# A change to a kernel

A Trainium2 kernel in raw Bass. Each change is traced through the code before it is run; then its result is given, and at the end why.

## The inputs

From the reference program:

~~~python
D_MODEL = 1024
BATCH = 1
SEQ = 512
DEPTH = 2
DEC_BATCH = 8
DEC_SEQ = 1
PAST_LEN = 2048
PAGE_SIZE = 128
N_A = DEPTH // 2
N_B = DEPTH - N_A
MIX_W = D_MODEL
MEM_W = D_MODEL // 4
TOK_W = MIX_W - MEM_W
H_A = 6
DH_A = TOK_W // H_A
H_B = 6
DV_B = TOK_W // H_B
DQK_B = DV_B // 2
H_M = 4
DH_M = MEM_W // H_M
N_MEM = 256
CHUNK = 128
Q_BLOCK = 128
N_GROUPS = 4
EXP_PER_GROUP = 4
N_EXPERTS = N_GROUPS * EXP_PER_GROUP
TOP_K_IN_GROUP = 2
D_EXPERT = D_MODEL // 4
ALPHA = (2.0 * DEPTH) ** 0.25
BETA = (8.0 * DEPTH) ** -0.25
LN_EPS = 1e-5
F32 = jnp.float32
A_SPLITS = (TOK_W, TOK_W, TOK_W, TOK_W, H_A, H_A, MEM_W)
B_SPLITS = (2 * H_B * DQK_B, MEM_W)
KV_SPLITS = (2 * H_B * DQK_B, H_B * DV_B)
A_IN = sum(A_SPLITS)
B_IN = sum(B_SPLITS)
KV_W = sum(KV_SPLITS)
kernel_name = 'yoco_mlstm_diffattn_hmoe_step'
~~~

The reference program's inputs, by name, type and shape:

~~~text
x_prompt: float32 [1, 512, 1024]
x_sample: float32 [8, 1, 1024]
mem_prompt: float32 [1, 256, 1024]
cache_mem_k: float32 [2, 8, 256, 4, 64]
cache_mem_v: float32 [2, 8, 256, 4, 64]
state_mlstm_C: float32 [1, 8, 6, 128, 128]
state_mlstm_n: float32 [1, 8, 6, 128]
state_mlstm_m: float32 [1, 8, 6]
cache_k: float32 [160, 128, 2, 6, 64]
cache_v: float32 [160, 128, 6, 128]
page_table: int32 [8, 16]
w_in_a: float32 [1, 1024, 3340]
b_igate: float32 [1, 6]
b_fgate: float32 [1, 6]
w_in_b: float32 [1, 1024, 1024]
lambda_qk: float32 [1, 4, 64]
subln_g: float32 [1, 128]
w_kv_shared: float32 [1024, 1536]
w_mem_kv: float32 [2, 1024, 512]
w_out: float32 [2, 1024, 1024]
ln_mix_g: float32 [2, 1024]
ln_mix_b: float32 [2, 1024]
ln_ffn_g: float32 [2, 1024]
ln_ffn_b: float32 [2, 1024]
w_group: float32 [2, 1024, 4]
b_group: float32 [2, 4]
w_router: float32 [2, 1024, 16]
b_router: float32 [2, 16]
w_e1: float32 [2, 16, 1024, 256]
w_e3: float32 [2, 16, 1024, 256]
w_e2: float32 [2, 16, 256, 1024]
~~~

## The kernel

This version passes the check below. Parts that the changes do not touch are left out, as marked.

~~~python
from contextlib import ExitStack
import numpy as np
import concourse.bass as bass
import concourse.mybir as mybir
F32 = mybir.dt.float32
I32 = mybir.dt.int32
U32 = mybir.dt.uint32
ALU = mybir.AluOpType
ACT = mybir.ActivationFunctionType
AX = mybir.AxisListType
P = 128
D = 1024
KC = D // P
SEQ = 512
NB = 8
TOK = SEQ + NB
HALF = TOK // 2
PT = SEQ // P
NT = PT + 1
# ... lines 20 to 29 left out
LAM_INIT = 0.8 - 0.6 * float(np.exp(-0.3))
NE = 16
NG = 4
# ... lines 33 to 38 stand in the diff
RANKS = ([(r, 4 if r == 0 else 3 if r < 7 else 2) for r in range(NR)],
         [(0, 5), (8, 1), (1, 5), (9, 1), (2, 4), (10, 1), (3, 4), (11, 1), (4, 3), (6, 2), (5, 3), (7, 2)])
CHUNKS = [[CAP // CH] * FIXED + [c for r, c in RANKS[l]] for l in range(2)]
NG = sum(CHUNKS[0]) * CH // P
assert all(sum(c) * CH == NG * P for c in CHUNKS)
ROWS0 = NG * P
ROWS = ROWS0 + OVER * OVR
# ... lines 46 to 48 left out
N_PHYS = 160
RING = 4
SLAB = KC * 512
def rows(t):
    return P if t < PT else NB
ORDER = [PT] + list(range(PT))
CONSTS = {}
def _constants():
    parts = []
    def add(name, a):
        CONSTS[name] = (sum(p.shape[1] for p in parts), a.shape[1])
        parts.append(a.astype(np.float32))
# ... lines 61 to 66 left out
    add("group_of", np.arange(P)[:, None] // 32 == np.arange(4)[None, :])
    row = np.arange(P)[:, None] % 32
    add("memdiag", (row == np.arange(HM * DM)[None, :] // DM) & (row < HM))
    add("diffdiag", (row % H == np.arange(H * P)[None, :] // P) & (row < 2 * H))
    add("map1", (row < H) * 1.0)
    add("map2", (row >= H) * 1.0)
    add("iota4", np.tile(np.arange(4)[None, :], (P, 5 * NT)))
    add("past", np.tile(OVR * np.arange(7)[None, :], (P, 1)))
    places = np.zeros((2, 2, NE))
    for l in range(2):
        begin = CH * (np.cumsum(CHUNKS[l]) - CHUNKS[l])
        for i, chunks in enumerate(CHUNKS[l]):
            at = i if i < FIXED else FIXED + RANKS[l][i - FIXED][0]
            places[l, :, at] = begin[i], CH * chunks
    add("places", np.tile(places.reshape(1, -1), (P, 1)))
    add("iotaov", np.tile(np.arange(OVER)[None, :], (P, 1)))
    valid = np.ones((P, NT, NE))
    valid[NB:, NT - 1] = 0
# ... lines 85 to 93 stand in the diff
    def link(self, eng, ins):
        self.n += 1
        ins.then_inc(self.sem, 1)
        eng.wait_ge(self.sem, self.n)
def build(nc, I, O, stop=None):
    ctx = ExitStack()
    with ctx:
        def sb(name, shape, dt=F32, c=ctx):
# ... lines 102 to 113 stand in the diff
        MEMV = sb("MEMV", [P, 2, MT, NMEM])
        MQ = sb("MQ", [P, MT, TOK])
        WR = sb("WR", [P, 2, KC, 20])
        NOV = sb("NOV", [P, 2], I32)
        SMALL = sb("SMALL", [P, 64])
        PG = sb("PG", [1, 4 * PAGES * 4], I32)
        base = nc.sbuf_base
# ... lines 121 to 127 stand in the diff
        proj_done = sem("proj_done")
        proj_act = sem("proj_act")
        proj_dve = sem("proj_dve")
# ... lines 131 to 157 left out
        XS = nc.dram_tensor("XS", (ROWS, D), F32, kind="Internal").ap()
        YS = nc.dram_tensor("YS", (ROWS, D), F32, kind="Internal").ap()
# ... lines 160 to 166 left out
        wg_in, consts_in, small_in, mem_in, rest_in = (sem_a(n) for n in ("wg_in", "consts_in", "small_in", "mem_in", "rest_in"))
        xs_zero, mk_done, mk_evac = sem_a("xs_zero"), sem_a("mk_done"), sem_a("mk_evac")
# ... lines 169 to 292 left out
        with nc.Block() as block:
            @block.sync
            def _(sp):
# ... lines 296 to 300 left out
                def state(h):
                    if h >= 2:
                        sp.wait_ge(state_out[h % 2], 16 * (h // 2))
                    sp.dma_start(CB[:, h % 2, :, :], I["C"][:, :, h, :].rearrange("b p d -> p b d")).then_inc(state_in[h % 2], 16)
# ... lines 305 to 307 left out
                def maxima(h):
                    sp.dma_start(MB[:, :], MROWS[h:h + 1, :].broadcast_to([P, SEQ])).then_inc(mb_in, 16)
# ... lines 310 to 313 left out
                def values(h):
                    if h > 0:
                        sp.wait_ge(cb_new, h)
                    sp.dma_start(VB[:, :, :].rearrange("p b d -> p (b d)"), VROWS[h:h + 1, :].broadcast_to([P, NB * P])).then_inc(vb_in, 16)
                sp.dma_start(WG[:, :, :], I["w_a"][:, :, 3072:3072 + 2 * H]).then_inc(wg_in, 16)
# ... lines 319 to 325 stand in the diff
                sp.wait_ge(gates_c, 1)
                sp.dma_start(MROWS, ROWM[:, :]).then_inc(row_out, 16)
                sp.wait_ge(row_out, 16)
# ... lines 329 to 333 left out
                weights(5)
                values_back(0)
                values(0)
# ... lines 337 to 343 stand in the diff
                for h in range(H):
                    if h + 1 < H:
                        sp.wait_ge(e_ready, h + 1)
# ... lines 347 to 364 left out
                for c in range(2):
                    sp.dma_start(WOUT0[:, c, :, :], I["w_out"][0][:, :, c * 512:(c + 1) * 512]).then_inc(wout_in, 16)
            @block.tensor
            def _(pe):
# ... lines 369 to 405 left out
                pe.wait_ge(consts_in, 16)
# ... lines 407 to 469 left out
            def _(act):
# ... lines 471 to 483 left out
                act.dma_start(SMALL[:, :], I["small"]).then_inc(small_in, 16)
# ... lines 485 to 500 left out
                for h in range(H):
# ... lines 502 to 504 left out
                    for j in range(PT):
                        last = nc.scalar.activation(KW[:, j, :], PB[7][:, j * P:(j + 1) * P], ACT.Copy, scale=WS[:, j, h:h + 1])
# ... lines 507 to 509 left out
                    nc.scalar.activation(CN[:, h, :], PB[7][:, 0:P + 1], ACT.Copy, scale=QSCALE).then_inc(cn_out, 1)
                    empty(after_num[h][0:2])
                    if h + 1 < H:
# ... lines 513 to 519 stand in the diff
                nc.scalar.activation(MEMKT[:, 0, :, :].rearrange("p a n -> p (a n)"), PB[4][:, :], ACT.Copy).then_inc(mk_evac, 1)
            @block.vector
            def _(dve):
                def link(ins):
                    dve_chain.link(dve, ins)
                ttt, tsc, stt = nc.vector.tensor_tensor, nc.vector.tensor_scalar, nc.vector.scalar_tensor_tensor
# ... lines 526 to 552 left out
                ttt(SR[:, 1, :], IG[:, SEQ:TOK], SLM[:, 1, :], ALU.subtract).then_inc(gates_c, 1)
                empty(first_v[2:])
                dve.wait_ge(consts_in, 16)
# ... lines 556 to 596 left out
                for h in range(H):
# ... lines 598 to 612 left out
                    link(stt(DEN[:, 0, :], DEN[:, 0, :], -1.0, DEN[:, 0, :], ALU.mult, ALU.max))
# ... lines 614 to 617 left out
                    for i in range(PT):
                        last = stt(SO[:, i, h * P:(h + 1) * P], num_of(i)[:, 0:P], DEN[:, 1, i:i + 1], SO[:, i, h * P:(h + 1) * P],
# ... lines 620 to 623 left out
                    empty(after_num[h])
                    dve.wait_ge(qc_ready, h + 1)
                    nc.vector.tensor_copy(SMP[:, h, :, :].rearrange("p a b -> p (a b)"), SMALLS).then_inc(sm_out, 1)
# ... lines 627 to 638 stand in the diff
        cm_in, qm_ready = sem("cm_in"), sem("qm_ready")
        ss_ready, ss_max, ss_exp = sem("ss_ready"), sem("ss_max"), sem("ss_exp")
        st2_ready, st2_out, so_ready, so_diag, sf_ready = (
            sem(n) for n in ("st2_ready", "st2_out", "so_ready", "so_diag", "sf_ready"))
        def memory_attention(l):
            with ExitStack() as st:
                PM = sb(f"PM{l}", [P, 2, PT, NMEM], c=st)
                PMT = sb(f"PMT{l}", [P, 2, MT, SEQ], c=st)
                MX = sb(f"MX{l}", [P, 2, 3, PT], c=st)
                QM = sb(f"QM{l}", [P, MT, NB, 32], c=st)
                CMK = sb(f"CMK{l}", [P, NB, MT, NMEM], c=st)
                CMV = sb(f"CMV{l}", [P, NB, MT, NMEM], c=st)
                PSM = sb(f"PSM{l}", [P, 2, NMEM], c=st)
                PST = sb(f"PST{l}", [P, 2, MT * P], c=st)
                OM = sb(f"OM{l}", [P, 2, NMEM], c=st)
                SX = sb(f"SX{l}", [P, 2, 4], c=st)
# ... lines 655 to 659 left out
                with nc.Block() as block:
                    @block.sync
                    def _(sp):
                        store(sp, O["mem_v"][0].rearrange("(t p) d -> p t d", p=P), MEMV[:, 0, :, :])
                        sp.dma_start(CMK[:, :, :, :], I["cmK"][l]).then_inc(cm_in, 16)
                        sp.dma_start(CMV[:, :, :, :], I["cmV"][l]).then_inc(cm_in, 16)
                        if l == 0:
# ... lines 667 to 670 left out
                            sp.wait_ge(rest_in, 48)
# ... lines 672 to 674 left out
                            sp.dma_start(X[:, 0:PT, :], I["x"].rearrange("(t p) d -> p t d", p=P)).then_inc(xres_in, 16)
                            sp.dma_start(X[0:NB, PT, :], I["xs"]).then_inc(xres_in, 16)
# ... lines 677 to 738 left out
                    def _(act):
# ... lines 740 to 746 left out
                        for hh in range(HM):
# ... lines 748 to 750 left out
                            nc.scalar.activation(PMT[:, hh % 2, 1, :], PB[5][:, :], ACT.Copy).then_inc(mt_out, 1)
# ... lines 752 to 754 left out
                            nc.scalar.activation(CAT[head_rows(hh), H + hh // 2, 0:SEQ], PB[6 + hh % 2][head_rows(hh), :],
                                                 ACT.Copy).then_inc(mo_out, 1)
# ... lines 757 to 761 left out
                    def _(dve):
                        def link(ins):
                            dve_chain.link(dve, ins)
# ... lines 765 to 768 left out
                        ttt, stt = nc.vector.tensor_tensor, nc.vector.scalar_tensor_tensor
# ... lines 770 to 778 left out
                        def sample_heads():
# ... lines 780 to 790 left out
                            ttt(CAT[:, 0:H, SEQ:TOK], acc, rden, ALU.mult).then_inc(smp_done, 1)
# ... lines 792 to 878 left out
        xgt_ready, xgt_out, h_done, s_ready, g_ready, gt_ready, gt_out, y_done, y_out = (
            sem(n) for n in ("xgt_ready", "xgt_out", "h_done", "s_ready", "g_ready", "gt_ready", "gt_out", "y_done", "y_out"))
# ... lines 881 to 884 left out
        xt_flat = XT[:, :, :].rearrange("p k n -> p (k n)")
        XG = cat_flat[:, 0:3 * D].rearrange("p (u d) -> p u d", u=3)
# ... lines 887 to 903 left out
        mem1_w, mem1_x, mem1_ready, mem1_out, mem1_kept = (sem(n) for n in ("mem1_w", "mem1_x", "mem1_ready", "mem1_out", "mem1_kept"))
# ... lines 905 to 907 left out
        def output_and_norm(l):
            with ExitStack() as st:
# ... lines 910 to 917 left out
                with nc.Block() as block:
                    @block.sync
                    def _(sp):
                        for c, name in enumerate(("ln_mix_g", "ln_mix_b")):
                            sp.dma_start(GB[:, c, :], I[name][l:l + 1, :].broadcast_to([P, D])).then_inc(ln_in, 16)
                        for e in (0, 3):
                            load_w13(sp, l, e, e)
                        if l == 0:
                            sp.dma_start(MEMT1[:, :, :], I["memT"]).then_inc(mem1_x, 16)
                            for c in range(2):
                                sp.dma_start(WM1[:, c, :, :], I["w_mem_kv"][1][:, :, 256 * c:256 * c + 256]).then_inc(mem1_w, 16)
# ... lines 929 to 976 left out
                    def _(act):
                        for i, t in enumerate(ORDER):
                            deviation_step(nc, act, t, n0 + i, LNS)
                            if i == NT - 1:
                                act.wait_ge(lgt_ready, 2 * l + 1)
# ... lines 982 to 987 stand in the diff
                    def _(dve):
                        dve_chain.link(dve, nc.vector.memset(LNS[:, :, 16:17], EPS))
                        dve.wait_ge(ln_in, 64 * l + 32)
                        if l == 0:
                            dve.wait_ge(xres_in, 32)
                        for i, t in enumerate(ORDER):
                            dve.wait_ge(mm_ready, m0 + i + 1)
                            r = rows(t)
                            for c in range(2):
                                if t < PT:
                                    last = nc.vector.scalar_tensor_tensor(X[:, t, 512 * c:512 * c + 512], X[:, t, 512 * c:512 * c + 512],
                                                                          ALPHA, PB[2 * (i % 2) + c][:, :], ALU.mult, ALU.add)
                                    continue
                                for j in range(4):
                                    x = X[0:NB, t, 512 * c + j * P:512 * c + (j + 1) * P]
                                    last = nc.vector.scalar_tensor_tensor(x, x, ALPHA, PB[2 * (i % 2) + c][32 * j:32 * j + NB, 0:P], ALU.mult, ALU.add)
                            last.then_inc(mm_used, 1)
                            dve.wait_ge(mm_used, m0 + i + 1)
# ... lines 1006 to 1019 stand in the diff
                if l == 0:
# ... lines 1021 to 1027 stand in the diff
                    if n == 3:
                        pe.wait_ge(mem1_out, 1)
                    for k in range(KC):
# ... lines 1031 to 1054 stand in the diff
                                 start=True, stop=False)
                pe.wait_ge(rk_in, 2 * l + 2)
# ... lines 1057 to 1066 stand in the diff
                            last = nc.tensor.transpose(PB[1][:, (a * MT + t) * P:(a * MT + t + 1) * P], MKN1[:, t, a * P:(a + 1) * P], ident)
                    last.then_inc(mem1_ready, 1)
            def on_act(act):
                if l == 0:
                    for n in range(4):
# ... lines 1072 to 1082 stand in the diff
            def weights_on_act(act):
                act.wait_ge(rt_exp, 2 * l + 1)
                nc.scalar.activation(T4[:, 0, :, :], T4[:, 0, :, :], ACT.Exp).then_inc(rt_exp, 1)
# ... lines 1086 to 1098 stand in the diff
                        nc.gpsimd.indirect_dma_start(XS, bass.IndirectOffsetOnAxis(ap=SLU[0:rows(t), q, t:t + 1], axis=0),
# ... lines 1100 to 1107 stand in the diff
                    dve_chain.link(dve, ins)
                tt, ts, stt, red = nc.vector.tensor_tensor, nc.vector.tensor_scalar, nc.vector.scalar_tensor_tensor, nc.vector.tensor_reduce
                def pick(out, x, m, tmp, first):
                    fours = lambda v: v.rearrange("p (g k) -> p g k", k=4)
                    shape = [P, m.shape[1], 4]
                    link(red(m, fours(x), AX.X, ALU.max))
                    link(tt(fours(tmp), fours(x), m.unsqueeze(2).broadcast_to(shape), ALU.is_equal))
                    link(stt(tmp, tmp, -99.0, const("iota4")[:, 0:4 * m.shape[1]], ALU.mult, ALU.add))
                    link(red(first, fours(tmp), AX.X, ALU.min))
                    link(tt(fours(out), fours(tmp), first.unsqueeze(2).broadcast_to(shape), ALU.is_equal))
                one, two, x4 = O5[:, 0, :], O4[:, 0, :], O4[:, 1, :]
                top, low = M5[:, 0, :], M4[:, 0, :]
                by_tile = lambda v: v.rearrange("p (t e) -> p t e", t=NT)
                extra, upto, start, zero = (OV[:, q, :] for q in range(4))
                square = [P, NR, NR]
                group = by_tile(one)[:, :, 0:4]
                def weigh():
                    tt(T4[:, 0, :, :], LG[:, :, 0:4], by_tile(top)[:, :, 0:1].broadcast_to([P, NT, 4]), ALU.subtract).then_inc(rt_exp, 1)
                    link(tt(T4[:, 1, :, :], by_tile(low), by_tile(top)[:, :, 1:5], ALU.subtract))
                    link(tt(T4[:, 1, :, :], T4[:, 1, :, :], group, ALU.mult))
                    red(SW2[:, 0, :], T4[:, 1, :, :], AX.X, ALU.add).then_inc(rt_done, 1)
                    nc.vector.tensor_copy(NOV[:, l:l + 1], upto[:, NE - 1:NE])
                    of = OVF[:, 0:OVER * NE].rearrange("p (k e) -> p k e", k=OVER)
                    link(tt(of, upto.unsqueeze(1).broadcast_to([P, OVER, NE]), const("iotaov").unsqueeze(2).broadcast_to([P, OVER, NE]), ALU.is_le))
                    link(red(ELF[:, 0:OVER], of, AX.X, ALU.add))
                    link(ts(ELF[:, 0:OVER], ELF[:, 0:OVER], float(NE - 1), None, ALU.min))
                    link(nc.vector.tensor_copy(EL[:, :], ELF[:, 0:OVER]))
                    dve.wait_ge(rt_exp, 2 * l + 2)
                    link(red(SW2[:, 3, :], T4[:, 0, :, :], AX.X, ALU.add))
                    link(nc.vector.reciprocal(SW2[:, 3, :], SW2[:, 3, :]))
                    dve.wait_ge(rt_done, 2 * l + 2)
                    link(ts(SW2[:, 1, :], SW2[:, 0, :], 1.0, None, ALU.add))
                    link(nc.vector.reciprocal(SW2[:, 1, :], SW2[:, 1, :]))
                    link(tt(WT2[:, 0, :], SW2[:, 1, :], SW2[:, 3, :], ALU.mult))
                    tt(WT2[:, 1, :], WT2[:, 0, :], SW2[:, 0, :], ALU.mult).then_inc(routed, 1)
                if rest:
                    return weigh()
# ... lines 1145 to 1150 stand in the diff
                link(last)
                pick(one, LG[:, :, :].rearrange("p t e -> p (t e)"), top, O5[:, 1, :], M5[:, 1, :])
                tt(GHV[:, :, :], group, by_tile(const("valid"))[:, :, 0:4], ALU.mult)
                link(stt(by_tile(x4), by_tile(one)[:, :, 4:20], -1e30, LG[:, :, 4:20], ALU.mult, ALU.add))
                pick(two, x4, low, O4[:, 2, :], M4[:, 1, :])
                for q, hot in enumerate((by_tile(one)[:, :, 4:20], by_tile(two))):
                    last = tt(MS[:, q, :, :].rearrange("p t (g k) -> p t g k", g=4), hot.rearrange("p t (g k) -> p t g k", g=4),
                              GHV[:, :, :].unsqueeze(3).broadcast_to([P, NT, 4, 4]), ALU.mult)
                link(last)
                link(tt(MS[:, 2, :, :], MS[:, 0, :, :], MS[:, 1, :, :], ALU.add))
                red(OTH[:, NT, :], MS[:, 2, :, :].rearrange("p t e -> p e t"), AX.X, ALU.add).then_inc(rk_in, 1)
                for t in range(NT - 1):
                    last = tt(OTH[:, t + 1, :], OTH[:, t, :], MS[:, 2, t, :], ALU.add)
# ... lines 1164 to 1166 left out
                dve.wait_ge(rk_ready, 2 * l + 1)
                rk = PB[3][:, 0:NT * NE].rearrange("p (t e) -> p t e", t=NT)
                count = PB[4][:, 0:NE]
# ... lines 1170 to 1176 stand in the diff
                        places[:, :, FIXED:NE].unsqueeze(2).broadcast_to([P, 2, NR, NR]), ALU.mult))
# ... lines 1178 to 1187 stand in the diff
                link(stt(zero, first_row, -float(ROWS0), cap, ALU.add, ALU.add))
                link(stt(start, start, float(OVR), zero, ALU.mult, ALU.subtract))
                every = [P, NT, NE]
                link(tt(RK[:, 0, :, :], rk, cap.unsqueeze(1).broadcast_to(every), ALU.is_ge))
                link(tt(RK[:, 0, :, :], RK[:, 0, :, :], start.unsqueeze(1).broadcast_to(every), ALU.mult))
                link(tt(RK[:, 0, :, :], rk, RK[:, 0, :, :], ALU.add))
                link(tt(RK[:, 0, :, :], RK[:, 0, :, :], first_row.unsqueeze(1).broadcast_to(every), ALU.add))
                for q in range(2):
                    link(tt(RK[:, 1, :, :], RK[:, 0, :, :], MS[:, q, :, :], ALU.mult))
                    link(red(SW2[:, q, :], RK[:, 1, :, :], AX.X, ALU.add))
                nc.vector.tensor_copy(SLU[:, :, :], SW2[:, 0:2, :]).then_inc(slot_ready, 1)
                dve.wait_ge(slot_ready, l + 1)
                link(tt(SORT[:, 0, :, :], OH[:, :, :].rearrange("p e q -> p q e"), const("iotaov")[:, FIXED:NE].unsqueeze(1).broadcast_to(square), ALU.mult))
                link(red(KEY[:, 0, :], SORT[:, 0, :, :], AX.X, ALU.add))
                nc.vector.tensor_copy(EXP[:, :], KEY[:, 0, :]).then_inc(exp_ready, 1)
            return dict(sp=on_sp, pe=on_pe, act=on_act, weights_act=weights_on_act, pool=on_pool, dve=on_dve)
        def experts(l, R):
# ... lines 1205 to 1211 stand in the diff
            def on_sp(sp):
                def expert_at(i):
                    rank = RANKS[l][i - FIXED][0]
                    return sp.value_load(R["EXP"][0:1, rank:rank + 1], min_val=0, max_val=NE - 1)
                of = {}
                sp.wait_ge(exp_ready, l + 1)
                if l == 0:
                    sp.wait_ge(mem1_ready, 4)
                for i in range(FIXED, NE + 1):
# ... lines 1221 to 1225 left out
                    if i > FIXED:
                        if i - 1 >= WRING:
                            sp.wait_ge(y_done, LAST[l][i - 1 - WRING] + BG + 1)
# ... lines 1229 to 1238 stand in the diff
                        pe.wait_ge(xgt_out, 2 * (g + BG))
                    for k in range(KC):
                        last = nc.tensor.transpose(PB[k // 4][:, (k % 4) * P:(k % 4 + 1) * P], XG[:, g % 3, k * P:(k + 1) * P], ident)
                    last.then_inc(xgt_ready, 1)
# ... lines 1243 to 1285 left out
            def on_act(act, between):
                def rows_in(g):
                    act.dma_start(XG[:, g % 3, :], XS[g * P:(g + 1) * P, :]).then_inc(xg_in[g % 3], 16)
                def turned(g):
                    act.wait_ge(xgt_ready, g + BG + 1)
                    if g + BG >= 2:
                        act.wait_ge(h_done, g + BG - 1)
                    nc.scalar.activation(XGT[:, g % 2, 0:4, :].rearrange("p k n -> p (k n)"), PB[0][:, :], ACT.Copy).then_inc(xgt_out, 1)
                    if PICKED + 3 <= g + 3 < NG:
                        rows_in(g + 3)
                def down(g):
# ... lines 1297 to 1301 left out
                    nc.scalar.activation(YB[g % 2][:, 0:512], PB[5][:, :], ACT.Copy).then_inc(y_out, 1)
                    act.wait_ge(y_out, 2 * (g + BG + 1))
                    act.dma_start(YS[g * P:(g + 1) * P, :], YB[g % 2]).then_inc(y_stored[g % 2], 16)
# ... lines 1305 to 1314 left out
            def on_dve(dve, between):
                def turned(g):
                    dve.wait_ge(xgt_ready, g + BG + 1)
# ... lines 1318 to 1320 left out
                def down(g):
# ... lines 1322 to 1326 left out
                    nc.vector.tensor_copy(YB[g % 2][:, 512:D], PB[6][:, :]).then_inc(y_out, 1)
# ... lines 1328 to 1344 left out
        def extra_tiles(l, R):
            EL = R["EL"]
# ... lines 1347 to 1349 left out
            def number(eng):
                eng.wait_ge(routed, l + 1)
# ... lines 1352 to 1357 left out
            def on_sp(sp):
                def body(k, n):
                    e = sp.value_load(EL[0:1, bass.ds(k, 1)], min_val=0, max_val=NE - 1)
                    sp.wait_ge(ov_y, n + 1)
                    sp.dma_start(W13[:, 0, :, :].rearrange("p k n -> p (k n)"), I["w13f"][l, bass.ds(e, 1)].rearrange("a p n -> (a p) n")).then_inc(ov_w1, 16)
                    sp.dma_start(WD2[:, 0, :, :].rearrange("p k n -> p (k n)"), I["w2f"][l, bass.ds(e, 1)].rearrange("a p n -> (a p) n")).then_inc(ov_w2, 16)
                    sp.dma_start(XO, XS[bass.ds(k * OVR + ROWS0, OVR), :]).then_inc(ov_x, 16)
                count, done = number(sp)
                sp.wait_ge(y_done, BG + NG)
                tiles(sp, count, done, body)
            def on_pe(pe):
# ... lines 1369 to 1390 left out
                pe.wait_ge(y_out, 2 * (BG + NG))
                tiles(pe, count, done, body)
            def on_act(act):
                def body(k, n):
                    act.wait_ge(ov_t, n + 1)
                    nc.scalar.activation(XOT[:, 0:4, :], PB[0][:, :].rearrange("p (k n) -> p k n", k=4)[:, :, 0:OVR], ACT.Copy).then_inc(ov_tc, 1)
# ... lines 1397 to 1399 left out
                    nc.scalar.activation(YO[:, 0:512], PB[5][0:OVR, :], ACT.Copy).then_inc(ov_yc, 1)
                    act.wait_ge(ov_yc, (n + 1) * 2)
                    act.dma_start(YS[bass.ds(k * OVR + ROWS0, OVR), :], YO).then_inc(ov_st, 16)
# ... lines 1403 to 1407 left out
                nc.scalar.activation(R["SW2"][0:1, 3, 0:1], R["SW2"][0:1, 3, 0:1], ACT.Copy).then_inc(y_all, 1)
            def on_dve(dve):
                def body(k, n):
# ... lines 1411 to 1417 left out
                    nc.vector.tensor_copy(YO[:, 512:D], PB[6][0:OVR, :]).then_inc(ov_yc, 1)
# ... lines 1419 to 1426 left out
        def combination(l, R):
# ... lines 1428 to 1432 left out
            SLU, WT2 = R["SLU"], R["WT2"]
            def on_sp(sp):
                sp.wait_ge(y_all, l + 1)
                for c, name in enumerate(("ln_ffn_g", "ln_ffn_b")):
                    sp.dma_start(GB[:, c, :], I[name][l:l + 1, :].broadcast_to([P, D])).then_inc(ln_in, 16)
            def on_pool(pool):
                pool.wait_ge(y_all, l + 1)
                for i, t in enumerate(ORDER):
                    for q in range(2):
                        nc.gpsimd.indirect_dma_start(YG[0:rows(t), i, q, :], None, YS,
                                                     bass.IndirectOffsetOnAxis(ap=SLU[0:rows(t), q, t:t + 1], axis=0)).then_inc(ys_in[t], 16)
            def on_act(act, behind=None):
                def weigh(i):
# ... lines 1446 to 1448 left out
                    nc.scalar.activation(YG[0:r, i, 0, :], YG[0:r, i, 0, :], ACT.Copy, scale=WT2[0:r, 0, t:t + 1]).then_inc(y_weighed, 1)
                def deviation(i):
# ... lines 1451 to 1455 left out
                    nc.scalar.activation(st[:, 14:15], st[:, 3:4], ACT.Sqrt, scale=1.0 / D, bias=st[:, 16:17]).then_inc(sd_ready, 1)
# ... lines 1457 to 1478 left out
            def on_dve(dve, first_tile=None):
                stt = nc.vector.scalar_tensor_tensor
                def residual(i):
# ... lines 1482 to 1490 left out
                    stt(x, y1, WT2[0:r, 1, t:t + 1], x, ALU.mult, ALU.add, accum_out=st[:, 0:1]).then_inc(sum_done, 1)
                    dve.wait_ge(sum_done, NT * l + i + 1)
                    nc.vector.tensor_scalar(st[:, 2:3], st[:, 0:1], -1.0 / D, None, ALU.mult).then_inc(var_ready, 1)
                def normed(i):
# ... lines 1495 to 1500 left out
                    stt(x, x, st[:, 15:16], GB[0:r, 1, :], ALU.mult, ALU.add).then_inc(xn_ready, 1)
# ... lines 1502 to 1511 left out
        def feed_forward(l):
            here = [WRING * 24576 + 2048]
            def t(name, shape, dt=F32):
                where = here[0]
                here[0] += -(-int(np.prod(shape[1:])) // 8) * 32
                return at(f"{name}_{l}", where, shape, dt)
            R = dict(LG=t("LG", [P, NT, 20]), GHV=t("GHV", [P, NT, 4]), T4=t("T4", [P, 2, NT, 4]), O5=t("O5", [P, 2, NT * 20]), M5=t("M5", [P, 2, NT * 5]),
                     O4=t("O4", [P, 3, NT * 16]), M4=t("M4", [P, 2, NT * 4]), MS=t("MS", [P, 3, NT, NE]), OTH=t("OTH", [P, NT + 1, NE]), RK=t("RK", [P, 2, NT, NE]),
# ... lines 1520 to 1526 stand in the diff
            def on_sp(sp):
                first["sp"](sp)
                work["sp"](sp)
# ... lines 1530 to 1539 left out
        def half_slab(n):
            if n == 3 or n >= 7:
                src, s = (I["w_b"], 3) if n == 3 else (I["w_kv"], n - 4)
                return src[:, :, s * 256:(s + 1) * 256]
            src = (I["w_b"], I["w_kv"])[n // 4]
            return src[:, :, 0:TOKW].rearrange("p k (a s d) -> s p k a d", a=2, s=3)[n % 4]
        def half_place(n, slot):
# ... lines 1547 to 1554 stand in the diff
        output_and_norm(0)
        if stop == "out0":
            return
        experts0, extra0, combine0 = feed_forward(0)
        WV = at("WV", 81920, [P, 3, KC, 256])
        Q12 = at("Q12", 81920, [P, H, TOK])
        K12 = at("K12", 94400, [P, H, TOK])
# ... lines 1562 to 1665 left out
        before, now, at_stream, at_softmax, last_at = [], 0.0, 0, 0, 0.0
# ... lines 1667 to 1671 left out
        for kind, n in items:
# ... lines 1673 to 1709 left out
        for k, (kind, n) in enumerate(items):
# ... lines 1711 to 1721 left out
        for (kind, n), mine in zip(items + [("end", 0)], before):
# ... lines 1723 to 1756 left out
        with nc.Block() as block:
            @block.sync
            def _(sp):
# ... lines 1760 to 1768 left out
                def load(n):
                    if n >= 4 * PAGES:
                        q, g = divmod(n - 4 * PAGES, 2)
                        sp.wait_ge(*place_free(n - 4))
                        sp.dma_start(page_slot(n)[:, 0:4 * MT * NMEM].rearrange("p (b m n) -> p b m n", b=4, m=MT),
                                     I[("cmK", "cmV")[q]][1][:, 4 * g:4 * g + 4, :, :]).then_inc(page_in[n % 4], 16)
                        return
                    pages = I["KP"] if n < 2 * PAGES else I["VP"]
                    ids = [sp.value_load(PG[0:1, n * 4 + j:n * 4 + j + 1], min_val=0, max_val=N_PHYS - 1) for j in range(4)]
# ... lines 1778 to 1792 left out
                for what, n in plan:
# ... lines 1794 to 1799 left out
                    else:
# ... lines 1801 to 1803 left out
                        for c in range(2):
                            sp.dma_start(WOUT0[:, c, :, :], I["w_out"][1][:, :, c * 512:(c + 1) * 512]).then_inc(wout_in, 16)
            @block.gpsimd
            def _(pool):
# ... lines 1808 to 1813 left out
                pool.dma_start(O["v"][SEQ:TOK, :], VN[0:NB, PT, :]).then_inc(kv_out, 16)
# ... lines 1815 to 2078 left out
            def _(act):
                def fill(f):
                    g, c = (f // 4, f % 4) if f < 8 else (f - 8, 4)
                    if c < 4:
                        act.wait_ge(page_used, g * PAGES + 4 * c + 4)
                        nc.scalar.activation(PP[:, g, 4 * c:4 * c + 4, :].rearrange("p q n -> p (q n)"), PB[6 + f % 2][:, :], ACT.Copy).then_inc(sc_out, 1)
                    else:
                        act.wait_ge(own_full, g + 1)
                        nc.scalar.activation(PN[:, g, :], PB[3][:, 0:NB], ACT.Copy).then_inc(own_out, 1)
# ... lines 2088 to 2145 left out
                for k, (kind, n) in enumerate(items):
# ... lines 2147 to 2153 left out
                    elif kind == "weights":
# ... lines 2155 to 2158 left out
                        nc.scalar.activation(WT[:, n % 2, 0:i + 1, :].rearrange("p j d -> p (j d)"), PB[4 + n % 2][:, 0:P * (i + 1)],
                                             ACT.Copy).then_inc(dt_out, 1)
# ... lines 2161 to 2173 left out
                    elif kind == "post":
                        act.wait_ge(ot_ready, n + 1)
                        nc.scalar.activation(CAT[:, n, 0:SEQ], post_bank(n)[:, :], ACT.Copy, scale=SMALL[:, 10:11]).then_inc(ot_out, 1)
                    elif kind == "mem":
# ... lines 2178 to 2180 left out
                        nc.scalar.activation(PMT[:, 1, :], PB[5][:, :], ACT.Copy).then_inc(mt_out, 1)
                    elif kind == "memv":
                        act.wait_ge(mo_ready, HM + n + 1)
                        nc.scalar.activation(CAT[head_rows(n), H + n // 2, 0:SEQ], PB[2 * (n % 2)][head_rows(n), :], ACT.Copy).then_inc(mo_out, 1)
                samples(len(items))
            @block.vector
            def _(dve):
                def link(ins):
                    dve_chain.link(dve, ins)
# ... lines 2190 to 2278 left out
                def scaled(h):
                    nc.vector.scalar_tensor_tensor(tokens_of(h), tokens_of(h), 1.0 - LAM_INIT,
                                                   SS[:, 2, h, :].unsqueeze(2).broadcast_to([P, PT, P]), ALU.mult, ALU.mult).then_inc(on_ready, 1)
# ... lines 2282 to 2314 left out
                for k, (kind, n) in enumerate(items):
                    if kind != "weights":
                        samples(k)
                    if kind == "unit":
                        unit(n)
                        if n == K_ALL - 1:
                            dve.wait_ge(proj_act, act_by(K_ALL))
                            dve.wait_ge(proj_dve, dve_by(K_ALL))
                            nc.vector.tensor_copy(KNEW[:, :, :], K12[:, :, SEQ:TOK]).then_inc(qd_ready, 1)
# ... lines 2324 to 2443 left out
def prepare(nc, inputs, stop=None):
    arrays, I, O = {}, {}, {}
    for name, a in lay_out(inputs).items():
        arrays["in_" + name] = a
        I[name] = nc.dram_tensor("in_" + name, a.shape, mybir.dt.from_np(a.dtype), kind="ExternalInput").ap()
    for name, shape in OUTS.items():
        O[name] = nc.dram_tensor("out_" + name, shape, F32, kind="ExternalOutput").ap()
# ... lines 2451 to 2461 left out
    return tuple(np.ascontiguousarray(a) for a in (
        y[:SEQ].reshape(1, SEQ, D), y[SEQ:].reshape(NB, 1, D),
        o["mem_k"].reshape(2, 1, NMEM, HM, DM), o["mem_v"].reshape(2, 1, NMEM, HM, DM),
        o["CN_p"][:, :, :P].transpose(1, 0, 2)[None, None], o["CN_p"][:, :, P].T[None, None], o["m_p"][:, 0][None, None],
        k[:SEQ][None], v[:SEQ].reshape(1, SEQ, H, P),
        o["C_s"].transpose(0, 2, 1, 3)[None], o["n_s"].transpose(2, 1, 0)[None], o["m_s"].T[None],
        k[SEQ:].reshape(NB, 1, 2, H, DM), v[SEQ:].reshape(NB, 1, H, P)))
~~~

## The check

Each version is built for the chip and then run in the instruction-level simulator with its race detector on. The run must end, and the outputs must be finite and agree with the reference within bounds. A version can fail by a data race, a semaphore race, a deadlock, NaN or inf, wrong values, a read of memory that it has not written, or a refusal by the build. The simulator fills memory that was never written with NaN and refuses most reads of bytes that still belong to an earlier tile.

## Change 1, to the kernel above

~~~diff
--- before.py
+++ after.py
@@ -33,6 +33,7 @@
 FE = 256
 CAP, OVR = 96, 64
 OVER = 16
+ZEROED = 24
 CH = 32
 FIXED = 4
 NR = NE - FIXED
@@ -85,9 +86,11 @@
     add("valid", valid.reshape(P, -1))
     seq = 4 * np.arange(2)[None, :, None] + np.arange(P)[:, None, None] // 32
     add("own", np.where(seq == np.arange(NB), 0.0, -1e30).reshape(P, -1))
-    add("rank", np.tile(np.arange(CAP)[None, :], (P, 1)))
+    add("rank", np.tile(np.arange(CAP)[None, :] - 1000.0, (P, 1)))
+    add("ids", np.stack([np.tile(np.arange(P)[:, None], (1, NT)), np.tile(P * np.arange(NT)[None, :], (P, 1))], -1).reshape(P, -1))
     return np.concatenate(parts, 1)
 CONST_ARRAY = _constants()
+LATER = CAP + 2 * NT
 class Chain:
     def __init__(self, sem):
         self.sem, self.n = sem, 0
@@ -102,12 +105,13 @@
             return c.enter_context(nc.sbuf_tensor(name, shape, dt))
         def sem(name):
             return ctx.enter_context(nc.semaphore(name))
-        C = sb("C", [P, CONST_ARRAY.shape[1] - CAP])
+        C = sb("C", [P, CONST_ARRAY.shape[1] - LATER])
         def const(name, r0=0, r1=P, c0=0, c1=None):
             at, n = CONSTS[name]
             return C[r0:r1, at + c0:at + (n if c1 is None else c1)]
         ident = const("ident")
         X = sb("X", [P, NT, D])
+        XT_AT = nc.sbuf_base
         XT = sb("XT", [P, KC, TOK])
         CAT = sb("CAT", [P, KC, TOK])
         MEMKT = sb("MEMKT", [P, 2, MT, NMEM])
@@ -121,7 +125,8 @@
         ring = sb("ring", [P, RING, SLAB])
         def at(name, offset, shape, dt=F32):
             return nc.alloc_sbuf_tensor_at(name, shape, dt, offset=base + offset)
-        RANK = at("RANK", 135776, [P, CAP])
+        RANK = at("RANK", 135776, [P, LATER])
+        IDS = at("IDS", 136224, [P, NT, 2], mybir.dt.bfloat16)
         W2 = at("W2", 49152, [P, 4, KC, 256])
         WOUT0 = at("WOUT0", 16384, [P, 2, KC, 512])
         PB = [ctx.enter_context(nc.psum_tensor(f"bank{i}", [P, 512], F32)) for i in range(8)]
@@ -319,7 +324,7 @@
                 for c in range(2):
                     sp.dma_start(XT[:, 4 * c:4 * c + 4, :], I["xT"][:, 4 * c:4 * c + 4, :]).then_inc(x_in[c], 16)
                 weights(0)
-                sp.dma_start(C[:, :], I["consts"][:, 0:CONST_ARRAY.shape[1] - CAP]).then_inc(consts_in, 16)
+                sp.dma_start(C[:, :], I["consts"][:, 0:CONST_ARRAY.shape[1] - LATER]).then_inc(consts_in, 16)
                 weights(1)
                 weights(2)
                 sp.dma_start(SW[:, 0, :, :], I["nT"]).then_inc(norm_in, 16)
@@ -337,7 +342,7 @@
                 sp.dma_start(MEMT[:, :, :], I["memT"]).then_inc(mem_in, 16)
                 sp.dma_start(WR[:, :, :, :], I["w_r"]).then_inc(rest_in, 16)
                 sp.dma_start(PG[:, :], I["pages"]).then_inc(rest_in, 16)
-                sp.dma_start(RANK[:, :], I["consts"][:, CONST_ARRAY.shape[1] - CAP:]).then_inc(rest_in, 16)
+                sp.dma_start(RANK[:, :], I["consts"][:, CONST_ARRAY.shape[1] - LATER:]).then_inc(rest_in, 16)
                 sp.wait_ge(gates_d, 1)
                 store(sp, O["m_p"], ROWA[:, SEQ - 1:SEQ])
                 store(sp, O["m_s"], SLM[:, 1, :])
@@ -513,7 +518,7 @@
                         exponentials(h + 1)
                     empty(after_num[h][2:])
                     if h == 4:
-                        act.wait_ge(xs_zero, 16 * (2 * (ROWS // P) - NG))
+                        act.wait_ge(xs_zero, 16 * ZEROED)
                     act.wait_ge(tokt_ready, h + 1)
                     nc.scalar.activation(CAT[:, h, 0:SEQ], PB[6][:, :], ACT.Copy).then_inc(tokt_out, 1)
                 act.wait_ge(mk_done, 1)
@@ -627,12 +632,13 @@
             @block.gpsimd
             def _(pool):
                 pool_chain.link(pool, nc.gpsimd.memset(ZERO, 0.0))
-                zeroed = [XS[g * P:(g + 1) * P, :] for g in range(ROWS // P)] + [YS[g * P:(g + 1) * P, :] for g in range(NG, ROWS // P)]
+                zeroed = [XS[g * P:(g + 1) * P, :] for g in range(FIXED * CAP // P, ROWS // P)] + [YS[g * P:(g + 1) * P, :] for g in range(NG, ROWS // P)]
+                assert len(zeroed) == ZEROED
                 for n, part in enumerate(zeroed):
                     if n % 3 == 0:
                         pool.wait_ge(proj_done, before_num[0][0]["n"] + 1 + 4 * (n // 3))
                     pool.dma_start(part, ZERO).then_inc(xs_zero, 16)
-                pool.wait_ge(xs_zero, 16 * (2 * (ROWS // P) - NG))
+                pool.wait_ge(xs_zero, 16 * ZEROED)
         xres_in = sem("xres_in")
         ms_ready, ms_max, ms_exp, ms_norm = sem("ms_ready"), sem("ms_max"), sem("ms_exp"), sem("ms_norm")
         mt_ready, mt_out, mo_ready, mo_out = sem("mt_ready"), sem("mt_out"), sem("mo_ready"), sem("mo_out")
@@ -982,6 +988,7 @@
                                 nc.scalar.activation(LT[:, 0:(PT - 1) * P], PB[2][0:20, 0:(PT - 1) * P], ACT.Copy)
                                 nc.scalar.activation(LT[:, SEQ:TOK], PB[2][0:20, 3 * P:3 * P + NB], ACT.Copy).then_inc(lgt_out, 1)
                             transposed_out(nc, act, t, n0 + i)
+                            act.dma_start(XN[t * P:t * P + rows(t), :], X[0:rows(t), t, :]).then_inc(xn_out, 16)
                         act.wait_ge(lgt_ready, 2 * l + 2)
                         nc.scalar.activation(LT[:, (PT - 1) * P:SEQ], PB[3][0:20, 0:P], ACT.Copy).then_inc(lgt_out, 1)
                     @block.vector
@@ -1006,14 +1013,13 @@
                             norm_steps(nc, dve, t, n0 + i, LNS, GB)
         rt_exp, rt_done, rk_in, rk_ready, slot_ready, xs_out = (
             sem(n) for n in ("rt_exp", "rt_done", "rk_in", "rk_ready", "slot_ready", "xs_out"))
-        PICKED = 2
-        HOT = xt_flat[:, 0:NT * PICKED * P].rearrange("p (t n) -> p t n", t=NT)
-        HOTS = [(e, CAP * e, min(CAP * e + CAP, PICKED * P)) for e in range(3)]
-        assert all(c == CAP // CH for c in CHUNKS[0][:3] + CHUNKS[1][:3])
+        PICKED = FIXED * CAP // P
+        XN = nc.dram_tensor("XN", (TOK, D), F32, kind="Internal").ap()
+        HOT = nc.alloc_sbuf_tensor_at("HOT", [P, NT, FIXED, CAP], mybir.dt.bfloat16, offset=XT_AT)
         def route(l, R):
-            LG, GHV, T4, O5, M5, O4, M4, MS, OTH, RK, SW2, SLU, WT2, OV, OVF, ELF, EL, SORT, OH, KEY, BC, EXP, RKS = (
+            LG, GHV, T4, O5, M5, O4, M4, MS, OTH, RK, SW2, SLU, WT2, OV, OVF, ELF, EL, SORT, OH, KEY, BC, EXP, RKS, IDX = (
                 R[n] for n in ("LG", "GHV", "T4", "O5", "M5", "O4", "M4", "MS", "OTH", "RK", "SW2", "SLU", "WT2", "OV", "OVF", "ELF", "EL",
-                               "SORT", "OH", "KEY", "BC", "EXP", "RKS"))
+                               "SORT", "OH", "KEY", "BC", "EXP", "RKS", "IDX"))
             places = const("places").rearrange("p (l q e) -> p l q e", l=2, q=2)[:, l]
             bias = SMALL[:, 16 + 20 * l:36 + 20 * l]
             def on_sp(sp):
@@ -1021,7 +1027,7 @@
                     sp.wait_ge(mem1_out, 4)
                     sp.dma_start(O["mem_k"][1].rearrange("(t p) d -> p t d", p=P), MKN1).then_inc(mem1_kept, 16)
                     sp.dma_start(O["mem_v"][1].rearrange("(t p) d -> p t d", p=P), MEMV[:, 1, :, :]).then_inc(mem1_kept, 16)
-            MEM1_BANKS = (0, 1, 7, 0)
+            MEM1_BANKS = (0, 1, 5, 0)
             def on_pe(pe):
                 def memory(n):
                     c, t = divmod(n, MT)
@@ -1031,24 +1037,16 @@
                         last = nc.tensor.matmul(PB[MEM1_BANKS[n]][:, 0:256], MEMT1[:, k, t * P:(t + 1) * P], WM1[:, c, k, :],
                                                 start=(k == 0), stop=(k == KC - 1))
                     last.then_inc(mem1_ready, 1)
-                def pick(g):
-                    banks = ((5, 6), (7, 4))[g]
-                    if g == 1:
-                        pe.wait_ge(count_read, l + 1)
-                        if l == 0:
-                            pe.wait_ge(mem1_out, 3)
+                def ids(g):
                     for t in range(NT):
-                        r = rows(t)
-                        pe.wait_ge(hot_ready, PICKED * NT * l + NT * g + t + 1)
-                        for c in range(2):
-                            last = nc.tensor.matmul(PB[banks[c]][:, :], HOT[0:r, t, g * P:(g + 1) * P], X[0:r, t, c * 512:(c + 1) * 512],
-                                                    start=(t == 0), stop=(t == NT - 1))
-                    last.then_inc(pick_ready, 1)
+                        hot = HOT[0:rows(t), t, :, :].rearrange("p e n -> p (e n)")
+                        last = nc.tensor.matmul(PB[7 if g == 0 else 6][:, 2 * g:2 * g + 2], hot[:, g * P:(g + 1) * P], IDS[0:rows(t), t, :],
+                                                start=(t == 0), stop=(t == NT - 1))
+                    return last
                 if l == 0:
                     pe.wait_ge(mem1_w, 32)
                     pe.wait_ge(mem1_x, 16)
-                    for n in range(3):
-                        memory(n)
+                    memory(0)
                 pe.wait_ge(rk_in, 2 * l + 1)
                 nc.tensor.matmul(PB[4][:, 0:NE], const("ones"), OTH[:, NT, :], start=True, stop=True).then_inc(rk_ready, 1)
                 nc.tensor.matmul(PB[3][:, 0:NT * NE], const("before"), MS[:, 2, :, :].rearrange("p t e -> p (t e)"),
@@ -1057,10 +1055,16 @@
                 nc.tensor.matmul(PB[3][:, 0:NT * NE], const("ones"), OTH[:, 0:NT, :].rearrange("p t e -> p (t e)"),
                                  start=False, stop=True).then_inc(rk_ready, 1)
                 if l == 0:
+                    memory(1)
+                pe.wait_ge(hot_ready, 2 * l + 1)
+                ids(0).then_inc(ids_ready, 1)
+                pe.wait_ge(hot_ready, 2 * l + 2)
+                for g in range(1, PICKED):
+                    last = ids(g)
+                last.then_inc(ids_ready, 1)
+                if l == 0:
+                    memory(2)
                     memory(3)
-                for g in range(PICKED):
-                    pick(g)
-                if l == 0:
                     pe.wait_ge(mem1_out, 2)
                     for a in range(MT):
                         for t in range(MT):
@@ -1072,11 +1076,6 @@
                         c, t = divmod(n, MT)
                         act.wait_ge(mem1_ready, n + 1)
                         nc.scalar.activation((MKN1, MEMV[:, 1, :, :])[c][:, t, :], PB[MEM1_BANKS[n]][:, 0:256], ACT.Copy).then_inc(mem1_out, 1)
-                for g in range(PICKED):
-                    act.wait_ge(pick_ready, PICKED * l + g + 1)
-                    for c in range(2):
-                        last = nc.scalar.activation(XG[:, g, c * 512:(c + 1) * 512], PB[((5, 6), (7, 4))[g][c]][:, :], ACT.Copy)
-                    last.then_inc(pick_out, 1)
                 if l == 0:
                     act.wait_ge(mem1_ready, 5)
                     nc.scalar.activation(MEMKT[:, 1, :, :].rearrange("p a n -> p (a n)"), PB[1][:, :], ACT.Copy).then_inc(mem1_out, 1)
@@ -1086,13 +1085,11 @@
                 act.wait_ge(rt_done, 2 * l + 1)
                 nc.scalar.activation(SW2[:, 0, :], SW2[:, 0, :], ACT.Exp).then_inc(rt_done, 1)
             def on_pool(pool):
-                pool.wait_ge(rank_kept, l + 1)
-                for es in (HOTS[0:2], HOTS[2:3]):
-                    for t in range(NT):
-                        for e, c0, c1 in es:
-                            last = nc.gpsimd.tensor_scalar(HOT[:, t, c0:c1], RANK[:, 0:c1 - c0], RKS[:, t, e:e + 1], MS[:, 2, t, e:e + 1],
-                                                           ALU.is_equal, ALU.mult)
-                        last.then_inc(hot_ready, 1)
+                pool.wait_ge(xn_out, 16 * NT * (l + 1))
+                for g in range(PICKED):
+                    pool.wait_ge(idx_ready, 2 * l + 1 + (g > 0))
+                    nc.gpsimd.indirect_dma_start(XG[:, g % 3, :], None, XN, bass.IndirectOffsetOnAxis(ap=IDX[:, g:g + 1], axis=0)
+                                                 ).then_inc(xg_first[g % 3], 16)
                 pool.wait_ge(slot_ready, l + 1)
                 for t in ORDER:
                     for q in range(2):
@@ -1100,8 +1097,7 @@
                                                      X[0:rows(t), t, :], None).then_inc(xs_out, 16)
                 pool.wait_ge(xs_out, 160 * (l + 1))
                 for g in range(PICKED, PICKED + 3):
-                    if g >= 3:
-                        pool.wait_ge(xgt_ready, l * NG + g - 2)
+                    pool.wait_ge(xgt_ready, l * NG + g - 2)
                     pool.dma_start(XG[:, g % 3, :], XS[g * P:(g + 1) * P, :]).then_inc(xg_first[g % 3], 16)
             def on_dve(dve, rest=False):
                 def link(ins):
@@ -1145,6 +1141,8 @@
                 nc.vector.memset(OTH[:, 0, :], 0.0)
                 nc.vector.tensor_copy(BC[:, :, 0:FIXED], places[:, :, 0:FIXED])
                 link(nc.vector.memset(LG[:, :, :], 0.0))
+                if l == 0:
+                    nc.vector.tensor_copy(IDS[:, :, :], RANK[:, CAP:LATER].rearrange("p (t c) -> p t c", t=NT))
                 for t in range(NT):
                     r = rows(t)
                     last = tt(LG[0:r, t, :], PB[2][0:r, t * 20:(t + 1) * 20], bias[0:r, :], ALU.add)
@@ -1170,7 +1168,15 @@
                 link(stt(KEY[:, 0, :], count[:, FIXED:NE], float(NE), const("iotaov")[:, FIXED:NE], ALU.mult, ALU.subtract))
                 link(tt(SORT[:, 0, :, :], KEY[:, 0, :].unsqueeze(1).broadcast_to(square), KEY[:, 0, :].unsqueeze(2).broadcast_to(square), ALU.is_gt))
                 dve.wait_ge(rk_ready, 2 * l + 2)
-                nc.vector.tensor_copy(RKS[:, :, :], rk[:, :, 0:3]).then_inc(rank_kept, 1)
+                link(stt(RKS[:, :, :], MS[:, 2, :, 0:FIXED], -1000.0, rk[:, :, 0:FIXED], ALU.mult, ALU.add))
+                for e in range(FIXED):
+                    last = tt(HOT[:, :, e, :], RANK[:, 0:CAP].unsqueeze(1).broadcast_to([P, NT, CAP]),
+                              RKS[:, :, e].unsqueeze(2).broadcast_to([P, NT, CAP]), ALU.is_equal)
+                    if e % 2 == 1:
+                        last.then_inc(hot_ready, 1)
+                dve.wait_ge(ids_ready, 2 * l + 1)
+                link(red(SW2[:, 4, 0:1], PB[7][:, 0:2], AX.X, ALU.add))
+                nc.vector.tensor_copy(IDX[:, 0:1], SW2[:, 4, 0:1]).then_inc(idx_ready, 1)
                 link(red(KEY[:, 1, :], SORT[:, 0, :, :], AX.X, ALU.add))
                 link(tt(OH[:, :, :], KEY[:, 1, :].unsqueeze(2).broadcast_to(square), const("iotaov")[:, 0:NR].unsqueeze(1).broadcast_to(square), ALU.is_equal))
                 link(tt(SORT[:, :, :, :], OH[:, :, :].unsqueeze(1).broadcast_to([P, 2, NR, NR]),
@@ -1178,10 +1184,14 @@
                 link(red(BC[:, :, FIXED:NE], SORT[:, :, :, :], AX.X, ALU.add))
                 past = OVF[:, 0:NE * 7].rearrange("p (e q) -> p e q", e=NE)
                 first_row, cap = BC[:, 0, :], BC[:, 1, :]
+                dve.wait_ge(ids_ready, 2 * l + 2)
+                found = PB[6][:, 2:2 * PICKED].rearrange("p (g c) -> p g c", c=2)
+                link(red(SW2[:, 4, 1:PICKED], found, AX.X, ALU.add))
+                nc.vector.tensor_copy(IDX[:, 1:PICKED], SW2[:, 4, 1:PICKED]).then_inc(idx_ready, 1)
                 link(tt(start, count, cap, ALU.subtract))
                 link(tt(past, start.unsqueeze(2).broadcast_to([P, NE, 7]),
                         const("past").unsqueeze(1).broadcast_to([P, NE, 7]), ALU.is_gt))
-                nc.vector.memset(zero, 0.0).then_inc(count_read, 1)
+                nc.vector.memset(zero, 0.0)
                 link(red(extra, past, AX.X, ALU.add))
                 link(nc.vector.tensor_tensor_scan(upto, extra, zero, 0.0, ALU.add, ALU.add))
                 link(tt(start, upto, extra, ALU.subtract))
@@ -1205,7 +1215,7 @@
             BG = l * NG
             def rows_landed(g):
                 if g < PICKED + 3:
-                    return xg_first[g % 3], 16 * (l + 1)
+                    return xg_first[g % 3], 16 * (2 * l + 1 + g // PICKED)
                 loads = lambda n: len([i for i in range(PICKED + 3, n) if i % 3 == g % 3])
                 return xg_in[g % 3], 16 * (loads(g + 1) + l * loads(NG))
             y_before = [l * len(range(u, NG, 2)) for u in range(2)]
@@ -1229,10 +1239,7 @@
                         load_w2(sp, l, i - 1, of[i - 1])
             def on_pe(pe):
                 def turn(g):
-                    if g < PICKED:
-                        pe.wait_ge(pick_out, PICKED * l + g + 1)
-                    else:
-                        pe.wait_ge(*rows_landed(g))
+                    pe.wait_ge(*rows_landed(g))
                     if l == 0 and g == 0:
                         pe.wait_ge(mem1_out, 5)
                     if g + BG > 0:
@@ -1520,7 +1527,7 @@
                      SW2=t("SW2", [P, 6, NT]),
                      OV=t("OV", [P, 4, NE]), OVF=t("OVF", [P, NE * OVER]), ELF=t("ELF", [P, OVER + 1]), EL=t("EL", [P, OVER], I32),
                      SORT=t("SORT", [P, 2, NR, NR]), OH=t("OH", [P, NR, NR]), KEY=t("KEY", [P, 2, NR]), BC=t("BC", [P, 2, NE]), EXP=t("EXP", [P, NR], I32),
-                     SLU=t("SLU", [P, 2, NT], U32), WT2=t("WT2", [P, 2, NT]), RKS=t("RKS", [P, NT, 3]))
+                     SLU=t("SLU", [P, 2, NT], U32), WT2=t("WT2", [P, 2, NT]), RKS=t("RKS", [P, NT, FIXED]), IDX=t("IDX", [P, PICKED], U32))
             assert here[0] <= 134016
             first = route(l, R)
             work = experts(l, R)
@@ -1547,8 +1554,9 @@
             return W2[:, slot, :, :] if n == 3 else W2[:, slot, :, :].rearrange("p k (a d) -> p k a d", a=2)
         memory_attention(0)
         nc.clear_and_free_semaphores(lent)
-        rank_kept, count_read, hot_ready, pick_ready, pick_out, exp_ready, routed = (
-            sem(n) for n in ("rank_kept", "count_read", "hot_ready", "pick_ready", "pick_out", "exp_ready", "routed"))
+        hot_ready, ids_ready, idx_ready, exp_ready, routed = (
+            sem(n) for n in ("hot_ready", "ids_ready", "idx_ready", "exp_ready", "routed"))
+        xn_out = sem("xn_out")
         xg_first = [sem(f"xg_first{i}") for i in range(3)]
         if stop == "mem0":
             return
~~~

### Trace

1. Hunks in order.
   - ZEROED=24 is added. Const "rank" is shifted by -1000, const "ids" is added, and LATER=CAP+2*NT.
   - XT_AT is recorded, RANK is widened, and IDS (bf16) goes at 136224.
   - The consts and RANK loads, the `xs_zero` waits and the zeroing list change.
   - ACT stores X tiles to XN (`xn_out`).
   - PICKED goes 2→3 and HOT becomes bf16 [P,5,4,96] at XT_AT.
   - MEM1_BANKS becomes (0,1,5,0). PE `ids` replaces `pick` (banks 7, 6), and the ACT pick copies are removed.
   - Pool gathers XG from XN. DVE builds RKS, HOT and IDX.
   - `count_read`, `rank_kept`, `pick_ready` and `pick_out` go; `ids_ready`, `idx_ready` and `xn_out` come.
   - `rows_landed` counts, `turn` and the R tiles change.

2. Zeroing count. CHUNKS[0] sums to 12+4+18+10=44, so NG=44*32/128=11, ROWS0=1408 and ROWS=1408+1024=2432=19*128. FIXED*CAP//P=384/128=3. The list has (19-3)+(19-11)=24 parts, equal to ZEROED, and 24 DMAs reach 16*24. Are XS rows 0..383, now unzeroed, ever read? Groups 0..2 come from XN, `pool.dma_start` starts at g=3 and the overflow reads start at ROWS0. They are never read.

3. Constants. "ids" stacks two (128,5) arrays, which reshape to 10 columns, so LATER=106. C keeps its former content, because both parts are appended last. RANK[:,0:96] is rank and RANK[:,96:106] is ids, viewed as [P,5,2], matching IDS. Values 0..127 and 0,128..512 are exact in bf16.

4. Space. RANK spans 135776..136200 and IDS spans 136224..136244, where the old RANK ended at 136160: growth is 84 bytes. The total cannot be formed, since part of the C width is left out. The visible stack tiles of `memory_attention` add about 57 KB to the 64 KB ring, so they end near 123000, below IDS. Tiles of the later attention phase near 136200 are left out.

5. R tiles. RKS goes from 15 elements (64 B) to 20 (96 B), and IDX adds 32 B. The sum from LG to IDX is 8640 B. With a start of WRING*24576+2048, WRING=5 gives 124928+8640=133568, under the 134016 assert. WRING's line is left out, but 6 would already have failed the old assert, and a smaller one leaves more room.

6. XN. The ACT DMA follows `transposed_out(nc, act, t, n0 + i)`, whose body is left out. ACT evacuates transposes that PE can make only from the normalized X tile, so X should be final there. Rows t*128 to t*128+rows(t) cover 0..519, which is TOK=520. Five DMAs add 80; pool waits `16 * NT * (l + 1)`, the full sum, so no partial count can satisfy it. X is next rewritten in the combination, behind `y_all`, which lies behind these gathers. The layer 1 store to XN follows the layer 0 gathers by the same path. `xn_out` is created before `output_and_norm(0)` is called.

7. One-hot. RKS = MS*(-1000)+rk. A chosen token gives rk-1000, equal to n-1000 exactly when rk=n<96. An unchosen one gives rk≥0, against at most -905, so no match. Invalid padding rows have MS=0 through GHV. A rank ≥96 matches nothing and stays with overflow. The `stt` has one PSUM operand (rk), which is legal, and its result is linked before HOT is built.

8. HOT location. It takes 5*4*96*2=3840 B at the start of XT, less than the former 5120 B. Could PE still be reading XT for logits? DVE reaches HOT after reading PB[2], which follows those logits through `lgt_ready` and the transposes. No reader of XT is pending.

9. `hot_ready`: increments at e=1 and e=3, so 2 per layer, and PE waits 2l+1 and 2l+2. VectorE is strict FIFO, so e=0 precedes e=1. Columns 0..127 need experts 0 and 1 only; groups 1 and 2 need experts 1..3. The waits cover what is read. IDS is written earlier on DVE at l=0 from RANK, whose load was waited for by SP (`rest_in, 48`) in an earlier block.

10. Matmuls. lhsT is [r,128] bf16 and rhs [r,2] bf16, with fp32 output; r=8 for t=4. g=0 writes PB[7][:,0:2]; g=1 writes PB[6][:,2:4]; g=2 writes PB[6][:,4:6]. Does the start at g=2 spoil g=1? g=1's group is finished, and by the Trainium skill's PSUM page `first_mm` clears bits, not data. Both columns are summed into the token id, at most 519. An empty slot gives id 0, a real row whose result nobody gathers. `found` is columns 2..5 viewed [P,2,2], reduced into SW2[:,4,1:3]; SW2 has 6 rows of 5.

11. Bank conflicts. DVE reads PB[7] while PE may write PB[6], then bank 5 and 0: disjoint. DVE reads PB[6] after `ids_ready` 2l+2, and PE then uses 5, 0 and 1. Memory n=0..3 uses banks 0, 1, 5, 0; n=3 waits `mem1_out` 1, so ACT has left bank 0. The transposes into bank 1 wait `mem1_out` 2, so n=1 is evacuated, and `turn(0)` waits 5.

12. Removed `count_read`. It kept pick(1) off bank 4, which no pick now uses. Could an expert matmul overwrite PB[3], PB[4], PB[6] or PB[7] while DVE still reads? The expert matmul needs XGT, half of which DVE copies in `turned(0)`, placed after the routing on DVE (`xgt_out` counts 2 per group). In program order that copy follows every read of rk, count and found. Only banks 0 and 1 are written sooner, and DVE does not read those in the route.

13. Deadlock check. DVE posts `hot_ready` 1 and 2, then waits `ids_ready` 1. PE needs memory(1), which at l=0 needs nothing from DVE, then `hot_ready` 1. DVE posts `idx_ready` 1, waits `ids_ready` 2, and posts the second. PE's memory(2) and memory(3) follow; ACT's n loop needs only `mem1_ready`. SP waits `mem1_ready` 4 before reusing weight memory. No cycle appears.

14. Gathers. Pool waits `idx_ready` 2l+1 for g=0 and 2l+2 for g=1,2, and IDX is U32, as SLU is. XG lies in CAT, whose output-projection reads ended in the previous phase. `xg_first[g%3]`: g=0..2 give 16, g=3..5 give 32; in layer 1, 48 and 64. `rows_landed` asks 16*(2l+1+g//3), the same values. The load for g=3 waits `xgt_ready` l*NG+1, so slot 0 is transposed and its first completion consumed before a second DMA joins the semaphore. ACT's later loads start at 6, matching range(PICKED+3, n).

15. The `zero` memset loses its increment. The scan reads it after `link(red(extra...))`, and DVE never waited on the old increment, so the linked later instruction still covers it by FIFO completion.

16. Weighing. No fault is met in the printed lines. The riskiest new access is the gather of XN through IDX into XG, closed by `pool.wait_ge(xn_out, 16 * NT * (l + 1))`, the `idx_ready` waits and the `xg_first` counts. Residual risk lies in IDS surviving the unseen later attention phase and in 84 more bytes near the top of SBUF. The forecast is a pass.

Verdict before the run: it passes the check (chance of passing: 82 in 100).

### Result

The version failed with a semaphore race.

~~~text
SemaphoreRace: Activation (I-2575) increments semaphore 127:xn_out from 0 to 16 but is not ordered after Pool (I-2312), which cleared it: on hardware the increment may land before that and be discarded.
~~~

## Trying a fix

The message says that Activation's I-2575 takes `xn_out`, semaphore 127, from 0 to 16 with no order after Pool's I-2312, which cleared it. Number 127 is therefore a recycled one: `nc.clear_and_free_semaphores(lent)` clears and frees the lent numbers, and the change creates `xn_out` just below it. The next call, `output_and_norm(0)`, holds the new `act.dma_start(XN[...], ...).then_inc(xn_out, 16)`. Its first completion can precede the clear. Step 6 checked that the name existed, not that its number was clear. The other new names are first posted in the later routing work. A repair must give `xn_out` a number outside the lent set, or order Activation behind Pool. Trading places with `slot_ready`, created before the clear and posted by DVE after `hot_ready`, does the first without adding to either allocation.

~~~diff
--- before.py
+++ after.py
@@ -1012,6 +1012,6 @@
                             dve.wait_ge(mm_used, m0 + i + 1)
                             norm_steps(nc, dve, t, n0 + i, LNS, GB)
-        rt_exp, rt_done, rk_in, rk_ready, slot_ready, xs_out = (
-            sem(n) for n in ("rt_exp", "rt_done", "rk_in", "rk_ready", "slot_ready", "xs_out"))
+        rt_exp, rt_done, rk_in, rk_ready, xn_out, xs_out = (
+            sem(n) for n in ("rt_exp", "rt_done", "rk_in", "rk_ready", "xn_out", "xs_out"))
         PICKED = FIXED * CAP // P
         XN = nc.dram_tensor("XN", (TOK, D), F32, kind="Internal").ap()
@@ -1557,5 +1557,5 @@
         hot_ready, ids_ready, idx_ready, exp_ready, routed = (
             sem(n) for n in ("hot_ready", "ids_ready", "idx_ready", "exp_ready", "routed"))
-        xn_out = sem("xn_out")
+        slot_ready = sem("slot_ready")
         xg_first = [sem(f"xg_first{i}") for i in range(3)]
         if stop == "mem0":
~~~

`xn_out` is now created before the clear, so its number should lie outside the freed set and its early increments meet no clear. `slot_ready` takes a recycled number, but DVE posts it behind `hot_ready`, which is recycled too and belongs to the same routing pass. The number of live semaphores is unchanged on both sides. What remains is a fault hidden behind the first, likely in the gathers, `IDS` across the attention phase, or the reuse of `HOT`. A pass is likely. Chance of passing: 80 in 100.

The patched version passed the check.

The pass confirms that giving `xn_out` a number outside the freed set removes the race, and that `slot_ready` can take a place after the clear; the patched version was not run on a chip. It cures the fault and adds no wait, so the change and its overlap stay whole. The two renamings were run together. The lines that fill `lent` are left out, so that `xn_out` now lies outside that set is read from the order of creation and from the pass. No other recycled name in the printed lines is posted in `output_and_norm(0)`.

## Why change 1 failed

The first increment of a reused semaphore has to be ordered after its clear. The rule comes from the message; that engines run unsynchronized except through semaphores is in the Trainium skill's architecture page. Before the change the names created just below the clear were first used in `feed_forward(0)`, and likely the end of the norm block ordered them.

A chip could be harmed: if the clear lands after an increment, Pool's wait for 80 from five DMAs is never met, which is a hang (not run).

The trace in hindsight. Step 6 went wrong. It wrote "`xn_out` is created before `output_and_norm(0)` is called" and took that as enough, asking only whether the Python name existed and the sum reached 80, not which hardware semaphore the name gets. The diff itself prints the freeing call directly above the new `sem(...)` lines, with only the `stop` test between them and the next phase in the printed code, and the Activation hunk shows the increment inside that phase. Step 1 listed `xn_out` as coming but did not record the free beside it. Step 13 looked for wait cycles only, so no step weighed a clear against an increment. Step 16 was false as well: it found no fault in the printed lines and took the wait on `xn_out` as closing the gather, though an increment that the clear discards leaves that count short. The patched version keeps the wait and the sum that step 6 checked and changes only where `xn_out` and `slot_ready` get their numbers.

To carry over. When a change creates a semaphore after a call that clears and frees others, treat it as a recycled number and find what orders its first increment after the clear; a use in the very next phase is the suspect, even if neighbours created on the same lines are used later and are safe.
